# A change to a kernel

A Trainium2 kernel in Tile. Each change is traced through the code before it is run; then its result is given, and at the end why.

## The inputs

From the reference program:

~~~python
D_MODEL = 2048
BATCH = 1
SEQ = 256
DEPTH = 2
N_MIXERS = 2
N_CONV_LAYERS = (DEPTH + 1) // 2
N_SB_LAYERS = DEPTH // 2
N_HEADS = 16
HEAD_DIM = D_MODEL // N_HEADS
CONV_WIDTH = 31
FFN_CONV_WIDTH = 3
D_FF = 5632
BLOCK_Q = 128
RMS_EPS = 1e-6
LN_EPS = 1e-5
kernel_name = "hybrid_conformer_stickbreaking_convffn_adaln"
_drawn_inputs = setup_inputs
def setup_inputs(seed: int = 0) -> dict:
    key = jax.random.key(seed)
    ks = jax.random.split(key, 24)
    D, F = D_MODEL, D_FF
    nrm = jax.random.normal
    f32 = jnp.float32
    return {
        'x': nrm(ks[0], (BATCH, SEQ, D), f32),
        'c': nrm(ks[1], (BATCH, D), f32),
        'mix_norm_g': 1.0 + 0.01 * nrm(ks[2], (DEPTH, D), f32),
        'mix_mod_w': nrm(ks[3], (DEPTH, D, 3 * D), f32) * (0.5 * D ** -0.5),
        'mix_mod_b': 0.01 * nrm(ks[4], (DEPTH, 3 * D), f32),
        'cv_pw1_w': nrm(ks[5], (N_CONV_LAYERS, D, 2 * D), f32) * D ** -0.5,
        'cv_pw1_b': 0.01 * nrm(ks[6], (N_CONV_LAYERS, 2 * D), f32),
        'cv_dw_w': nrm(ks[7], (N_CONV_LAYERS, CONV_WIDTH, D), f32) * CONV_WIDTH ** -0.5,
        'cv_dw_b': 0.01 * nrm(ks[8], (N_CONV_LAYERS, D), f32),
        'cv_ln_g': 1.0 + 0.01 * nrm(ks[9], (N_CONV_LAYERS, D), f32),
        'cv_ln_b': 0.01 * nrm(ks[10], (N_CONV_LAYERS, D), f32),
        'cv_pw2_w': nrm(ks[11], (N_CONV_LAYERS, D, D), f32) * D ** -0.5,
        'cv_pw2_b': 0.01 * nrm(ks[12], (N_CONV_LAYERS, D), f32),
        'sb_qkv_w': nrm(ks[13], (N_SB_LAYERS, D, 3 * D), f32) * D ** -0.5,
        'sb_o_w': nrm(ks[14], (N_SB_LAYERS, D, D), f32) * D ** -0.5,
        'ffn_norm_g': 1.0 + 0.01 * nrm(ks[15], (DEPTH, D), f32),
        'ffn_mod_w': nrm(ks[16], (DEPTH, D, 3 * D), f32) * (0.5 * D ** -0.5),
        'ffn_mod_b': 0.01 * nrm(ks[17], (DEPTH, 3 * D), f32),
        'ffn_up_w': nrm(ks[18], (DEPTH, D, 2 * F), f32) * D ** -0.5,
        'ffn_dw_w': nrm(ks[19], (DEPTH, FFN_CONV_WIDTH, 2 * F), f32) * FFN_CONV_WIDTH ** -0.5,
        'ffn_dw_b': 0.01 * nrm(ks[20], (DEPTH, 2 * F), f32),
        'ffn_down_w': nrm(ks[21], (DEPTH, F, D), f32) * F ** -0.5,
        'final_norm_g': 1.0 + 0.01 * nrm(ks[22], (D,), f32),
    }
def setup_inputs(seed=0):
    import zlib
    import numpy as np
    out = dict(_drawn_inputs(seed))
    spreads = {}
    factors = {'mix_norm_g': 8.0,
     'mix_mod_b': 5.209,
     'cv_pw1_b': 8.0,
     'cv_dw_b': 8.0,
     'cv_ln_g': 8.0,
     'cv_ln_b': 21.606,
     'cv_pw2_b': 8.0,
     'ffn_norm_g': 8.0,
     'ffn_mod_b': 5.09,
     'ffn_dw_b': 8.0,
     'final_norm_g': 32.481}
    for name, (base, spread) in spreads.items():
        noise = np.random.default_rng([zlib.crc32(name.encode()), seed]).standard_normal(out[name].shape)
        drawn = base * np.exp(spread * noise) if base else spread * noise
        out[name] = __import__('jax').numpy.asarray(drawn.astype(out[name].dtype))
    for name, factor in factors.items():
        out[name] = (out[name] * factor).astype(out[name].dtype)
    return out
~~~

## The kernel

This version passes the check below. Parts that the changes do not touch are left out, as marked.

~~~python
import math
from contextlib import ExitStack
import numpy as np
import concourse.bass as bass
import concourse.tile as tile
from concourse import mybir
from concourse._compat import with_exitstack
F32 = mybir.dt.float32
F32R = mybir.dt.float32r
AF = mybir.ActivationFunctionType
ALU = mybir.AluOpType
PSUM = bass.MemoryType.PSUM
P = 128
PB = 8
PW = PB * P
RMS_EPS = 1e-6
LN_EPS = 1e-5
FIRST = 4
STAGGER = 2
POOL_TAPS = 12
POOL_TAPS = (11, 12)
PRODUCTS = 16
HEAD = 16
UBUFS = 9
M0 = 8
MOD_AHEAD = 2
ROWS = 2
RATES = {"pw2": (0.7, 0.0), "up": (0.25, 0.25), "down": (0.4, 0.0), "qk": (0.3, 0.0), "v": (0.3, 0.0),
         "o": (0.3, 0.0), "up00a": (0.0, 0.0), "qk0a": (0.0, 0.0)}
PRIORITY = 100
def plan(nbs, kts, first, stagger=4):
    seq = []
    if first > 1:
        head, nbs = nbs[:first], nbs[first:]
        s = min(stagger, len(kts) // 2)
        seq += [(n, k) for k in kts[:len(kts) - s] for n in head]
        seq += [(n, k) for n in head for k in kts[len(kts) - s:]]
    return seq + [(n, k) for n in nbs for k in kts]
class Cfg:
    def __init__(self, D, T, H, F, CW, FW):
        self.D, self.T, self.H, self.F, self.CW, self.FW = D, T, H, F, CW, FW
        KD = self.KD = D // P
        KF = self.KF = F // P
        self.GH = 4
        self.rows0 = min(ROWS, KD // 4)
        def columns(items):
            cols, n = {}, 0
            for name, k in items:
                cols[name] = (n, n + k)
                n += k
            return cols, n
        items = []
        items += [("mix_g1", KD), ("mix_b1", 3 * KD)]
# ... lines 54 to 78 left out
        GH = self.GH
# ... lines 80 to 93 left out
def hybrid_trunk(ctx: ExitStack, tc: tile.TileContext, cfg: Cfg, io: dict):
    nc = tc.nc
    D, T, H = cfg.D, cfg.T, cfg.H
    KD, KF, CW, FW = cfg.KD, cfg.KF, cfg.CW, cfg.FW
    NT = T // P
    SC = 1.0 / math.sqrt(D // H)
    const = ctx.enter_context(tc.tile_pool(name="const", bufs=1))
    xpool = ctx.enter_context(tc.tile_pool(name="xpool", bufs=1))
    hpool = ctx.enter_context(tc.tile_pool(name="hpool", bufs=1))
    raw_pool = ctx.enter_context(tc.tile_pool(name="raw", bufs=6))
    w_pool = ctx.enter_context(tc.tile_pool(name="wsplit", bufs=4))
    tmp = ctx.enter_context(tc.tile_pool(name="tmp", bufs=2))
    mpool = ctx.enter_context(tc.tile_pool(name="mpool", bufs=3))
    acc = ctx.enter_context(tc.tile_pool(name="acc", bufs=5, space=PSUM))
    aux = ctx.enter_context(tc.tile_pool(name="aux", bufs=1, space=PSUM))
    def psum_acc():
        return acc.tile([P, 512], F32, name="ps")
    def psum_a():
        return aux.tile([P, 512], F32, name="auxa")
    def psum_b():
        return aux.tile([P, 512], F32, name="auxb", bufs=2)
    def t256(name="t", bufs=6):
        return tmp.tile([P, T], F32, name=name, bufs=bufs)
    xall = xpool.tile([P, KD * T], F32, name="x")
    xs = [xall[:, k * T:(k + 1) * T] for k in range(KD)]
    csr = const.tile([P, D], F32, name="csr")
    par = const.tile([P, cfg.ncols], F32, name="par")
    cst = const.tile([P, P + 16], F32, name="cst")
    tri = cst[:, 0:P]
    sel = cst[:, P:P + 16]
    ones_d = const.tile([P, P], F32, name="ones_d")
    nc.vector.memset(ones_d, 1.0 / D)
    ones = const.tile([P, P], F32, name="ones")
    nc.vector.memset(ones, 1.0)
    eps_r = const.tile([P, 1], F32, name="eps_r")
    nc.vector.memset(eps_r, RMS_EPS)
    eps_l = const.tile([P, 1], F32, name="eps_l")
    nc.vector.memset(eps_l, LN_EPS)
    one_c = const.tile([P, 1], F32, name="one_c")
    nc.vector.memset(one_c, 1.0)
    cpar = {}
    def pc(name, i0=0, n=None):
        if name in cfg.ccols:
            t, (a, b) = cpar["t"], cfg.ccols[name]
        else:
            t, (a, b) = par, cfg.cols[name]
        return t[:, a:b] if n is None else t[:, a + i0:a + i0 + n]
    side = []
    fill = []
    pace = {"rate": 0.0, "credit": 0.0, "side": 0.0, "steps": 0.0, "heads": 2}
    def advance(gens, k):
        for g in list(gens[:k]):
            if next(g, "end") == "end":
                gens.remove(g)
    def tick():
        pace["steps"] += pace["side"]
        while pace["steps"] >= 1.0:
            pace["steps"] -= 1.0
            advance(side, pace["heads"])
        pace["credit"] += pace["rate"]
        while pace["credit"] >= 1.0:
            pace["credit"] -= 1.0
            advance(fill, 1)
    def in_order(n0):
        last = {}
        for ins in list(nc.cur_bb.bb.instructions)[n0:]:
            if ins.engine in last:
                tc.add_manual_dep(ins, last[ins.engine].name,
                                  mybir.DependencyInfo(mybir.DependencyClass.NoSync, mybir.DependencyReason.DATA),
                                  reason="in_order")
            if ins.engine in (nc.tensor.engine, nc.vector.engine, nc.scalar.engine, nc.gpsimd.engine):
                last[ins.engine] = ins
    def drain(gens):
        while gens:
            advance(gens, 1)
    stream = [(name, i) for name in cfg.order for i in range(-(-len(cfg.plans[name]) // PB))]
    raws, parts = [], []
    look = {"at": 0, "load": 1, "split": 1}
    def load(src, dst):
        tc.keep_in_program_order(nc.sync.dma_start(dst, src))
    def load_next():
        name, i = stream[len(raws)]
        blocks = cfg.plans[name][i * PB:(i + 1) * PB]
        n = len(blocks) * P
        v = raw_pool.tile([P, PW], F32, name="raw")
        load(io["w_" + name][i, :, :n], v[:, :n])
        raws.append((blocks, v, n))
    def split_next():
        blocks, v, n = raws[len(parts)]
        if stream[len(parts)][0] == "pw1":
            parts.append((blocks, v, None))
            return
        wh = w_pool.tile([P, PW], F32R, name="wh")
        wl = w_pool.tile([P, PW], F32R, name="wl")
        nc.scalar.copy(wh[:, :n], v[:, :n])
        nc.vector.tensor_tensor(wl[:, :n], v[:, :n], wh[:, :n].bitcast(F32), op=ALU.subtract)
        parts.append((blocks, wh, wl))
    def pieces(name):
        for i in range(-(-len(cfg.plans[name]) // PB)):
            at = look["at"]
            assert stream[at] == (name, i)
            look["at"] += 1
            while len(raws) < min(len(stream), at + 1 + look["load"]):
                load_next()
            while len(parts) < min(len(stream), at + 1 + look["split"]):
                split_next()
            yield parts[at]
    def set_rate(name):
        for stem, rate in RATES.items():
            if name.startswith(stem):
                pace["rate"], pace["credit"] = rate
    def gemm(name, xh, xl, done, after=None, width=None, halves=0):
        set_rate(name)
        left, ps, paired = {}, {}, []
        for nb, _ in cfg.plans[name]:
            left[nb] = left.get(nb, 0) + 1
        for blocks, wh, wl in pieces(name):
            for b, (nb, kt) in enumerate(blocks):
                first = nb not in ps
                if first and len(ps) < halves:
                    first = not paired
                    bank = psum_acc() if first else paired.pop()
                    ps[nb] = bank[:, 0:T] if first else bank[:, T:2 * T]
                    if first:
                        paired.append(bank)
                elif first:
                    ps[nb] = psum_acc()[:, :width or T]
                o = ps[nb]
                left[nb] -= 1
                c = slice(b * P, (b + 1) * P)
                nc.tensor.matmul(o, wh[:, c], xh[kt], start=first, stop=False, skip_group_check=halves > 0)
                nc.tensor.matmul(o, wh[:, c], xl[kt], start=False, stop=False, skip_group_check=halves > 0)
                nc.tensor.matmul(o, wl[:, c], xh[kt], start=False, stop=left[nb] == 0, skip_group_check=halves > 0)
                if left[nb] == 0:
                    with tc.high_priority(offset=PRIORITY):
                        done(nb, ps[nb])
            (after or tick)()
    modv = {m: const.tile([P, 3 * KD], F32, name=f"v_{m}") for m in ("mix0", "ffn0", "mix1", "ffn1")}
    mt_at = {"mix0": list(range(2 * KD)), "ffn0": list(range(4 * cfg.rows0, KD)) + list(range(2 * KD, 3 * KD))}
    mr_at = {"mix0": list(range(2 * KD // 4, 3 * KD // 4)),
             "ffn0": list(range(cfg.rows0)) + list(range(KD // 4, 2 * KD // 4))}
    bname = {"mix0": "mix_b0", "ffn0": "ffn_b0", "mix1": "mix_b1", "ffn1": "ffn_b1"}
    gname = {"mix0": "mix_g0", "ffn0": "ffn_g0", "mix1": "mix_g1", "ffn1": "ffn_g1"}
    macc = const.tile([P, 3 * KD], F32, name="macc")
    moda, have = {}, set()
    def mod_load(m, nb):
        v = mpool.tile([P, D], F32, name="mraw")
        load(io["mt_" + m][mt_at[m].index(nb) if m in mt_at else nb], v)
        return v
    def mod_reduce(m, nb, v):
        nc.vector.tensor_tensor_reduce(out=v, in0=v, in1=csr, scale=1.0, scalar=0.0, op0=ALU.mult, op1=ALU.add,
                                       accum_out=macc[:, nb:nb + 1])
    def mod_sum(m, nb, n):
        nc.vector.tensor_tensor(modv[m][:, nb:nb + n], macc[:, nb:nb + n], pc(bname[m], nb, n), op=ALU.add)
    def mod_scale(m, k0, n):
        if m not in moda:
            moda[m] = const.tile([P, KD], F32, name="a_" + m)
        nc.vector.scalar_tensor_tensor(moda[m][:, k0:k0 + n], modv[m][:, KD + k0:KD + k0 + n], 1.0,
                                       pc(gname[m], k0, n), op0=ALU.add, op1=ALU.mult)
    def mod_part(m, part, first=0):
        ahead = []
        for nb in range(part * KD + first, (part + 1) * KD):
            ahead.append((nb, mod_load(m, nb)))
            if len(ahead) > 1:
                mod_reduce(m, *ahead.pop(0))
            yield
        mod_reduce(m, *ahead.pop(0))
        mod_sum(m, part * KD + first, KD - first)
        if part == 1:
            mod_scale(m, 0, KD)
        have.add((m, part))
        yield
    def need(m, *parts):
        while not all((m, p) in have for p in parts):
            advance(fill, 1)
    def gate(m, nb):
        return modv[m][:, 2 * KD + nb:2 * KD + nb + 1]
    def h_tiles(i):
        return [hpool.tile([P, T + 2], F32R, name=f"{n}{i}") for n in ("hh", "hl")]
    def split_act(t, hh, hl, bias=None):
        if bias is None:
            nc.scalar.copy(hh, t)
            nc.vector.tensor_tensor(hl, t, hh.bitcast(F32), op=ALU.subtract)
        else:
            nc.scalar.activation(hh, t, AF.Identity, bias=bias)
            nc.vector.scalar_tensor_tensor(hl, t, bias, hh.bitcast(F32), op0=ALU.add, op1=ALU.subtract)
    class Rms:
        def __init__(self):
            self.n = 0
            self.sum = tmp.tile([P, T], F32, name="sumsq", bufs=1)
        def add(self, x, engine=nc.gpsimd):
            sq = self.sum if self.n == 0 else t256()
            nc.scalar.activation(sq, x, AF.Square)
            self.n += 1
            self.last = sq
            if 1 < self.n < KD:
                engine.tensor_tensor(self.sum, self.sum, sq, op=ALU.add)
        def rstd(self):
            ps = psum_b()
            nc.tensor.matmul(ps[:, :T], ones_d, self.sum, start=True, stop=False)
            nc.tensor.matmul(ps[:, :T], ones_d, self.last, start=False, stop=True)
            return rstd_of(ps, eps_r)
    def act_tables(name):
        tc.keep_in_program_order(nc.scalar.preload_act_table_set(name))
    def rstd_of(ps, eps):
        std = t256()
        nc.scalar.activation(std, ps[:, :T], AF.Sqrt, bias=eps)
        rs = tmp.tile([P, T], F32, name="rstd", bufs=1)
        nc.vector.reciprocal(rs, std)
        return rs
    def modulate_tile(m, kt, rs, pool=False):
        t = t256()
        hh, hl = [v[:, :T] for v in h_tiles(kt)]
        a, b = moda[m][:, kt:kt + 1], modv[m][:, kt:kt + 1]
        if pool:
            nc.gpsimd.tensor_tensor(t, xs[kt], rs, op=ALU.mult)
            nc.scalar.activation(t, t, AF.Identity, bias=b, scale=a)
            split_act(t, hh, hl)
        else:
            nc.vector.scalar_tensor_tensor(t, xs[kt], a, rs, op0=ALU.mult, op1=ALU.mult)
            split_act(t, hh, hl, bias=b)
        return hh, hl
    class Entry:
        def __init__(self, m):
            self.m, self.rms, self.raw, self.h = m, Rms(), {}, {}
            self.rs, self.shifted = None, 0
        def add(self, kt):
            need(self.m, 1)
            self.rms.add(xs[kt])
            a = moda[self.m][:, kt:kt + 1]
            hh, hl = h_tiles(kt)
            nc.scalar.activation(hh[:, :T], xs[kt], AF.Copy, scale=a)
            nc.vector.scalar_tensor_tensor(hl[:, :T], xs[kt], a, hh[:, :T].bitcast(F32), op0=ALU.mult, op1=ALU.subtract)
            self.raw[kt] = hh, hl
            if (self.m, 0) in have:
                self.shift()
        def shift(self):
            for kt in range(self.shifted, len(self.raw)):
                hh, hl = self.raw[kt]
                b = modv[self.m][:, kt:kt + 2]
                nc.scalar.copy(hh[:, T:], b)
                nc.vector.tensor_tensor(hl[:, T:], b, hh[:, T:].bitcast(F32), op=ALU.subtract)
            self.shifted = len(self.raw)
        def product(self, name, done, table=None):
# ... lines 338 to 353 left out
            def scaled(nb, ps):
                b = tmp.tile([P, 2], F32, name="bcol", bufs=4)
                t = t256()
                nc.vector.tensor_copy(b, ps[:, T:T + 2])
                nc.vector.tensor_tensor(t, ps[:, :T], self.rs, op=ALU.mult)
                nc.scalar.activation(t, t, AF.Identity, bias=b[:, 0:1])
                done(nb, t)
            gemm(name, [self.raw[k][0] for k in range(KD)], [self.raw[k][1] for k in range(KD)], scaled, after=after,
                 width=T + 2)
            return [self.h[k][0] for k in range(KD)], [self.h[k][1] for k in range(KD)]
    with ExitStack() as cv:
        cpool = cv.enter_context(tc.tile_pool(name="conv", bufs=1))
        early = ExitStack()
        cpool2 = early.enter_context(tc.tile_pool(name="conv2", bufs=1))
        cpar["t"] = cpool.tile([P, cfg.nccols], F32, name="cpar")
        crow = mpool.tile([P, D], F32, name="mraw")
# ... lines 370 to 374 left out
        for kt in range(KD):
            rms.add(xs[kt], nc.vector)
        for k in range(0, D, 512):
            ps = psum_acc()
            nc.tensor.matmul(ps, ones[0:1, :], crow[0:1, k:k + 512], start=True, stop=True)
            nc.scalar.activation(csr[:, k:k + 512], ps, AF.Silu)
        rs = rms.rstd()
        cs = cpool.tile([P, KD], F32, name="cs")
        nc.scalar.activation(cs, pc("c"), AF.Silu)
        hot = cpool.tile([P, KD, 63], F32, name="hot")
        nc.vector.memset(hot, 0.0)
        nc.vector.tensor_copy(hot[:, :, 31:32], cs.unsqueeze(2))
        rows_of = [("mix0", 2 * KD // 4, KD // 4), ("ffn0", KD // 4, KD // 4), ("ffn0", 0, cfg.rows0)]
        row_chunks = [(m, c0 + i, k0) for m, c0, n in rows_of for i in range(n) for k0 in range(0, KD, 4)]
        row_tiles = []
        def row_tile():
            while row_chunks and len(row_tiles) < 1 + MOD_AHEAD:
                m, c, k0 = row_chunks.pop(0)
                v = mpool.tile([P, 4 * 512], F32, name="mraw")
                load(io["mr_" + m][mr_at[m].index(c), :, k0 * 512:(k0 + 4) * 512], v)
                row_tiles.append(v)
            return row_tiles.pop(0)
        def mod_rows(m, c0, n):
            ps = psum_a()
            for i in range(n):
                for k0 in range(0, KD, 4):
                    v = row_tile()
                    first, last = i == 0 and k0 == 0, i == n - 1 and k0 + 4 >= KD
                    for g in range(4):
                        nc.tensor.matmul(ps[32 * g:32 * g + 32, :], hot[:, k0 + g, 31 - i:63 - i],
                                         v[:, g * 512:(g + 1) * 512], start=first, stop=last,
                                         tile_position=(0, 32 * g))
                    yield
            rows = cpool.tile([P, 512], F32, name="rows")
            nc.scalar.copy(rows, ps)
            yield
            ps2 = psum_a()
            for b in range(4):
                nc.tensor.matmul(ps2[:, b * n:(b + 1) * n], rows[:, b * P:(b + 1) * P], sel[:, :n],
                                 start=True, stop=True)
            o = modv[m][:, c0 * 4:(c0 + n) * 4].rearrange("p (c b) -> p b c", b=4)
            bias = pc(bname[m], c0 * 4, n * 4).rearrange("p (c b) -> p b c", b=4)
            nc.vector.tensor_tensor(o, ps2[:, :4 * n].rearrange("p (b c) -> p b c", b=4), bias, op=ALU.add)
        def mods0():
            yield from mod_rows(*rows_of[0])
            nc.vector.tensor_tensor(gb, modv["mix0"][:, 2 * KD:3 * KD], pc("pw2_b"), op=ALU.mult)
            have.add(("mix0", 2))
            yield
            yield from mod_rows(*rows_of[1])
            mod_scale("ffn0", 0, KD)
            have.add(("ffn0", 1))
            yield
            yield from mod_rows(*rows_of[2])
            yield from mod_part("ffn0", 0, 4 * cfg.rows0)
        gb = cpool.tile([P, KD], F32, name="gb")
        ready = {"k": 0}
        ys = [cpool.tile([P, T], F32, name=f"y{j}") for j in range(KD)]
        for kt in range(KD):
            nc.gpsimd.tensor_tensor(ys[kt], xs[kt], rs, op=ALU.mult)
        hf = [hpool.tile([P, T + 2], F32R, name=f"hh{kt}")[:, :T].bitcast(F32) for kt in range(KD)]
        act_tables("sigmoid_and_others")
        def start_tile():
            kt = ready["k"]
            if kt == KD:
                return
            for nb in (KD + kt, kt):
                mod_reduce("mix0", nb, mod_load("mix0", nb))
                mod_sum("mix0", nb, 1)
            mod_scale("mix0", kt, 1)
            nc.scalar.activation(hf[kt], ys[kt], AF.Identity, bias=modv["mix0"][:, kt:kt + 1],
                                 scale=moda["mix0"][:, kt:kt + 1])
            ready["k"] += 1
        PADW = CW - 1
        us = [cpool2.tile([P, PADW + T], F32, name=f"u{i}") for i in range(UBUFS)]
        for u in us:
            nc.gpsimd.memset(u[:, :PADW], 0.0)
        m1 = cpool2.tile([P, T], F32, name="m1")
        dm = cpool.tile([P, T], F32, name="dm")
        banks, left = {}, {}
        homes = [psum_b, psum_acc, psum_b, psum_a] + [psum_acc] * 4
        def pw1_piece(piece):
            blocks, w, _ = piece
            for b, (nb, kt) in enumerate(blocks):
                j = nb % KD
                first = j not in banks
                if first:
                    banks[j], left[j] = (homes.pop(0) if homes else psum_acc)(), 2 * KD
                left[j] -= 1
                nc.tensor.matmul(banks[j][:, nb // KD * T:(nb // KD + 1) * T], w[:, b * P:(b + 1) * P], hf[kt],
                                 start=first, stop=left[j] == 0, skip_group_check=True)
        def gate_act(j):
            sg = t256()
            nc.scalar.activation(sg, banks[j][:, T:2 * T], AF.Sigmoid, bias=pc("pw1_b", j + KD, 1))
            return sg
        def gate_mul(j, sg):
            nc.vector.scalar_tensor_tensor(us[j % UBUFS][:, PADW:], banks.pop(j)[:, :T], pc("pw1_b", j, 1), sg,
                                           op0=ALU.add, op1=ALU.mult)
        tap = lambda j, k: pc("cdw", j * CW + k, 1)
        conv_ps = {}
        def conv_first(j):
            conv_ps[j] = psum_b()[:, :T]
            nc.scalar.activation(conv_ps[j], us[j % UBUFS][:, PADW:], AF.Identity, bias=pc("cdb", j, 1),
                                 scale=tap(j, PADW))
        def conv_tap(j, k):
            nc.vector.scalar_tensor_tensor(conv_ps[j], us[j % UBUFS][:, k:k + T], tap(j, k), conv_ps[j],
                                           op0=ALU.mult, op1=ALU.add)
        prods = {}
        def conv_prod(j, i):
            pr = hpool.tile([P, T + 2], F32R, name=f"hl{(sum(prods.values())) % PRODUCTS}")[:, :T].bitcast(F32)
            prods[j] = prods.get(j, 0) + 1
            nc.scalar.activation(pr, us[j % UBUFS][:, i:i + T], AF.Copy, scale=tap(j, i))
            return pr
        def conv_sum(j):
            nc.vector.tensor_tensor(ys[j], ys[j], conv_ps.pop(j), op=ALU.add)
        st = {}
        def y_sum(j):
            if j in (0, M0):
                st["b"] = psum_acc()
            nc.tensor.matmul(st["b"][:, :T], ones_d, ys[j], start=j in (0, M0), stop=j in (M0 - 1, KD - 1))
        def first_mean():
            nc.scalar.activation(m1, st["b"][:, :T], AF.Copy, scale=KD / M0)
            nc.vector.tensor_tensor(dm, st["b"][:, :T], m1, op=ALU.subtract)
            st["sq"] = psum_acc()
        def y_centre(j):
            nc.vector.tensor_tensor(ys[j], ys[j], m1, op=ALU.subtract)
        def y_square(j):
            sq = t256()
            nc.scalar.activation(sq, ys[j], AF.Square)
            return sq
        def y_square_sum(j, sq):
            nc.tensor.matmul(st["sq"][:, :T], ones_d, sq, start=j == 0, stop=j == KD - 1)
        start_tile()
        pw1 = pieces("pw1")
        for i in range(KD * HEAD // PB):
            pw1_piece(next(pw1))
            if (i + 1) % (HEAD // PB) == 0:
                start_tile()
        fill.append(mods0())
        look["load"], look["split"] = 5, 3
        load(io["params"], par)
        load(io["consts"], cst)
        here = len(nc.cur_bb.bb.instructions)
        NH = HEAD // 2
        gates_at = {}
        for i in range(NH, KD):
            gates_at.setdefault(min(2 * (i - NH) + 2, i - 1), []).append(i)
        centred, squares, squared = 0, [], []
        sgs = {j: gate_act(j) for j in range(2)}
        for j in range(2):
            gate_mul(j, sgs.pop(j))
        conv_first(0)
        for _ in range(4):
            pw1_piece(next(pw1))
        for c in range(KD):
            np_ = POOL_TAPS[c > M0]
            nd = PADW - np_
            late = gates_at.get(c, [])
            if c == M0 + 1:
                first_mean()
            squared, squares = [(j, y_square(j)) for j in squares], []
            prev = None
            made = 0
            for s in range(nd):
                conv_tap(c, np_ + s)
                while made < min(np_, (s + 1) * np_ // (nd - 4) + 1):
                    pr = conv_prod(c, made)
                    if made == 1:
                        nc.gpsimd.tensor_tensor(ys[c], prev, pr, op=ALU.add)
                    elif made > 1:
                        nc.gpsimd.tensor_tensor(ys[c], ys[c], pr, op=ALU.add)
                    prev = pr
                    made += 1
                if c == 0 and s % 2 == 1 and 2 + s // 2 < NH:
                    j = 2 + s // 2
                    gate_mul(j, gate_act(j))
                if c < KD - 2 and s in (0, nd // 2):
                    pw1_piece(next(pw1))
                if s == 2 or s == nd // 2 + 2 and c % 2 == 0:
                    advance(fill, 1)
                if s == 10 and c > 0:
                    conv_sum(c - 1)
                if s == 12:
                    for j in late:
                        sgs[j] = gate_act(j)
                if s == 15:
                    for j in late:
                        gate_mul(j, sgs.pop(j))
                if s == (16 if c + 1 in late else 11) and c + 1 < KD:
                    conv_first(c + 1)
                if s in (12, 14, 16) and c > M0 and centred < c:
                    y_centre(centred)
                    squares.append(centred)
                    centred += 1
            if c > 0:
                y_sum(c - 1)
            for j, sq in squared:
                y_square_sum(j, sq)
        squared = [(j, y_square(j)) for j in squares]
        conv_sum(KD - 1)
        for j in range(centred, KD):
            y_centre(j)
            squared.append((j, y_square(j)))
        for j, sq in squared[:-1]:
            y_square_sum(j, sq)
        y_sum(KD - 1)
        y_square_sum(*squared[-1])
        act_tables("sqrt_and_others")
        in_order(here)
        for _ in range(8):
            advance(fill, 1)
        nc.vector.tensor_tensor(dm, dm, st["b"][:, :T], op=ALU.add)
        var = t256()
        nc.scalar.activation(var, dm, AF.Square)
        nc.vector.tensor_tensor(var, st["sq"][:, :T], var, op=ALU.subtract)
        rs = rstd_of(var, eps_l)
        act_tables("silu_and_others")
        nc.vector.tensor_tensor(dm, dm, rs, op=ALU.mult)
        early.close()
        zpool = cv.enter_context(tc.tile_pool(name="z", bufs=1))
        zs = []
        for j in range(KD):
            t = t256()
            nc.gpsimd.tensor_tensor(t, ys[j], rs, op=ALU.mult)
            nc.vector.tensor_tensor(t, t, dm, op=ALU.subtract)
            nc.scalar.activation(t, t, AF.Silu, bias=pc("ln_b", j, 1), scale=pc("ln_g", j, 1))
            zs.append([zpool.tile([P, T], F32R, name=f"{n}{j}") for n in ("zh", "zl")])
            split_act(t, *zs[j])
        entry = Entry("ffn0")
        def pw2_done(nb, ps):
            need("mix0", 2)
            t = t256()
            nc.scalar.activation(t, ps[:, :T], AF.Identity, bias=gb[:, nb:nb + 1], scale=gate("mix0", nb))
            nc.vector.tensor_tensor(xs[nb], xs[nb], t, op=ALU.add)
            entry.add(nb)
        act_tables("sqrt_and_others")
        gemm("pw2", [z[0] for z in zs], [z[1] for z in zs], pw2_done, halves=8)
        drain(fill)
    def ffn(i, entry, out):
        m = f"ffn{i}"
        NG = KF // 2 + 1
        with ExitStack() as fs:
            gpool = fs.enter_context(tc.tile_pool(name=f"g{i}", bufs=1))
            gh, gl = [None] * KF, [None] * KF
            pend = {}
            def conv3(ps, nb):
                y = t256()
                w = lambda k: pc(f"fdw{i}", nb * FW + k, 1)
                nc.scalar.activation(y, ps[:, :T], AF.Identity, bias=pc(f"fdb{i}", nb, 1), scale=w(FW - 1))
                for k in range(FW - 1):
                    s = FW - 1 - k
                    nc.vector.scalar_tensor_tensor(y[:, s:], ps[:, :T - s], w(k), y[:, s:],
                                                   op0=ALU.mult, op1=ALU.add)
                return y
            def up_done(nb, ps):
                pend[nb] = conv3(ps, nb)
                j = nb % KF
                if not (j in pend and j + KF in pend):
                    return
                yg, yv = pend.pop(j), pend.pop(j + KF)
                s = t256()
                nc.scalar.activation(s, yg, AF.Silu)
                nc.vector.tensor_tensor(s, s, yv, op=ALU.mult)
                gh[j] = gpool.tile([P, T], F32R, name=f"gh{j % NG}")
                gl[j] = gpool.tile([P, T], F32R, name=f"gl{j % NG}")
                nc.scalar.copy(gh[j], s)
                nc.vector.tensor_tensor(gl[j], s, gh[j].bitcast(F32), op=ALU.subtract)
            def down_done(h):
                def done(nb, ps):
                    nc.vector.scalar_tensor_tensor(xs[nb], ps[:, :T], gate(m, nb), xs[nb],
                                                   op0=ALU.mult, op1=ALU.add)
                    if h == 1 and i == 0:
                        out.add(nb)
                    elif h == 1:
                        out.add(xs[nb])
                        nc.scalar.activation(xs[nb], xs[nb], AF.Copy, scale=pc("fin_g", nb, 1))
                return done
            hh, hl = entry.product(f"up{i}0a", up_done)
            gemm(f"up{i}0b", hh, hl, up_done)
            gemm(f"up{i}1a", hh, hl, up_done)
            need(m, 2)
            gemm(f"down{i}0", gh, gl, down_done(0))
            gemm(f"up{i}1b", hh, hl, up_done)
            act_tables("sqrt_and_others")
            gemm(f"down{i}1", gh, gl, down_done(1))
    def mods1():
        yield from mod_part("ffn0", 2)
        for m, part in (("mix1", 1), ("mix1", 0), ("mix1", 2), ("ffn1", 1), ("ffn1", 0), ("ffn1", 2)):
            yield from mod_part(m, part)
    fill.append(mods1())
    entry1 = Entry("mix1")
    ffn(0, entry, entry1)
    pace["side"] = 1.0
    with ExitStack() as at:
        apool = at.enter_context(tc.tile_pool(name="attn", bufs=1))
        t2 = at.enter_context(tc.tile_pool(name="attn2", bufs=2))
        GH = cfg.GH
        VN = GH * P
        oh, ol = [None] * H, [None] * H
        CO = T + P
        qk, vs = {}, {}
        tri_r = apool.tile([P, P], F32R, name="tri_r")
        nc.scalar.copy(tri_r, tri)
        def attention(h):
# ... lines 678 to 682 left out
            e = t2.tile([P, CO], F32, name="e", bufs=3)
            nc.scalar.activation(e, z, AF.Abs)
            nc.scalar.activation(e, e, AF.Exp, scale=-1.0)
            lg = t2.tile([P, CO], F32, name="lg")
            nc.scalar.activation(lg, e, AF.Ln, bias=one_c)
            mk = t2.tile([P, CO], F32, name="e", bufs=3)
            nc.vector.scalar_tensor_tensor(mk, z, 0.0, lg, op0=ALU.max, op1=ALU.add)
            nc.vector.scalar_tensor_tensor(lg, z, 0.0, lg, op0=ALU.min, op1=ALU.subtract)
            for c0 in (0, T):
                nc.gpsimd.affine_select(out=mk[:, c0:c0 + P], in_=mk[:, c0:c0 + P], pattern=[[1, P]],
                                        compare_op=ALU.is_gt, fill=0.0, base=0, channel_multiplier=-1)
            mh = t2.tile([P, CO], F32R, name="mh", bufs=1)
            ml = t2.tile([P, CO], F32R, name="ml", bufs=1)
            yield
            nc.scalar.copy(mh, mk)
            nc.vector.tensor_tensor(ml, mk, mh.bitcast(F32), op=ALU.subtract)
            yield
            yield
            sp = psum_b()
            nc.tensor.matmul(sp[:, :CO], tri_r, mh, start=True, stop=False)
            nc.tensor.matmul(sp[:, :CO], tri_r, ml, start=False, stop=False)
            nc.tensor.matmul(sp[:, P:T], ones, mk[:, T:CO], start=False, stop=True)
            nc.vector.tensor_tensor(lg, lg, sp[:, :CO], op=ALU.subtract)
            a = t2.tile([P, CO], F32, name="e", bufs=3)
            nc.scalar.activation(a, lg, AF.Exp)
            for c0 in (0, T):
                nc.gpsimd.affine_select(out=a[:, c0:c0 + P], in_=a[:, c0:c0 + P], pattern=[[1, P]],
                                        compare_op=ALU.is_gt, fill=0.0, base=0, channel_multiplier=-1)
            yield
            yield
            op = psum_b()
            nc.tensor.matmul(op[:, 0:P], v[:, 0, vc:vc + P], a[:, 0:P], start=True, stop=True)
            nc.tensor.matmul(op[:, P:T], v[:, 0, vc:vc + P], a[:, P:T], start=True, stop=False)
            nc.tensor.matmul(op[:, P:T], v[:, 1, vc:vc + P], a[:, T:CO], start=False, stop=True)
            oh[h] = apool.tile([P, T], F32R, name=f"oh{h}")
            ol[h] = apool.tile([P, T], F32R, name=f"ol{h}")
            nc.scalar.copy(oh[h], op[:, :T])
            nc.vector.tensor_tensor(ol[h], op[:, :T], oh[h].bitcast(F32), op=ALU.subtract)
        def start_head(h):
            if h in qk and H + h in qk and h // GH in vs:
                side.append(attention(h))
        def qk_done(nb, ps):
            if nb < H:
                t = t2.tile([P, T], F32, name="q", bufs=2)
                nc.scalar.activation(t, ps[:, :T], AF.Copy, scale=SC)
            else:
                t = t2.tile([P, T], F32, name="k", bufs=3)
                nc.vector.tensor_copy(t, ps[:, :T])
            qk[nb] = t
            start_head(nb % H)
        def v_product(g):
# ... lines 734 to 736 left out
            KP = PB // GH
            for blocks, wh, wl in pieces(name):
                for k in range(len(blocks) // GH):
                    kt = blocks[k * GH][1]
                    w = slice(k * VN, (k + 1) * VN)
                    for t in range(NT):
                        xh, xl = hh[kt][:, t * P:(t + 1) * P], hl[kt][:, t * P:(t + 1) * P]
                        o = vps[t][:, :VN]
                        nc.tensor.matmul(o, xh, wh[:, w], start=kt == 0, stop=False)
                        nc.tensor.matmul(o, xh, wl[:, w], start=False, stop=False)
                        nc.tensor.matmul(o, xl, wh[:, w], start=False, stop=kt == KD - 1)
                tick()
            v = t2.tile([P, NT, VN], F32, name="v")
# ... lines 750 to 764 left out
        def o_done(nb, ps):
            nc.vector.scalar_tensor_tensor(xs[nb], ps[:, :T], gate("mix1", nb), xs[nb], op0=ALU.mult, op1=ALU.add)
            entry.add(nb)
# ... lines 768 to 779 left out
def _cols(v):
    return np.ascontiguousarray(np.asarray(v).reshape(-1, P).T)
def _pack(w, seq):
    K, N = w.shape
    w4 = w.reshape(K // P, P, N // P, P)
    n = -(-len(seq) // PB)
    out = np.zeros((n, P, PB, P), np.float32)
    for i, (nb, kt) in enumerate(seq):
        out[i // PB, :, i % PB] = w4[kt, :, nb]
    return out.reshape(n, P, PW)
def _rows(w, n):
    K, N = w.shape
    return np.ascontiguousarray(w.reshape(K // P, P, N // n, n).transpose(2, 1, 0, 3)).reshape(N // n, P, -1)
def layout(inp, H):
    inp = {k: np.asarray(v) for k, v in inp.items()}
    x = inp["x"][0]
    T, D = x.shape
    F = inp["ffn_down_w"].shape[1]
    CW, FW = inp["cv_dw_w"].shape[1], inp["ffn_dw_w"].shape[1]
    cfg = Cfg(D, T, H, F, CW, FW)
    KD, KF = cfg.KD, cfg.KF
    par = np.zeros((P, cfg.ncols), np.float32)
    cpar = np.zeros((P, cfg.nccols), np.float32)
    def put(name, a):
        s, e = cfg.cols[name]
        par[:, s:e] = a
    def cput(name, a):
        s, e = cfg.ccols[name]
        cpar[:, s:e] = a
# ... lines 809 to 861 left out
def build(nc, cfg, arrays):
    io = {k: nc.dram_tensor(f"in_{k}", v.shape, F32, kind="ExternalInput").ap() for k, v in arrays.items()}
    io["out"] = nc.dram_tensor("out_0", (cfg.KD // 2, P, 2 * cfg.T), F32, kind="ExternalOutput").ap()
    with tile.TileContext(nc) as tc:
        hybrid_trunk(tc, cfg, io)
def unpack(cfg, o):
    o = o.reshape(cfg.KD // 2, P, 2, cfg.T).transpose(0, 2, 1, 3).reshape(cfg.D, cfg.T)
    return np.ascontiguousarray(o.T).reshape(1, cfg.T, cfg.D)
N_HEADS = 16
def kernel(**inputs):
    import concourse.bacc as bacc
    from concourse.bass_utils import run_bass_kernel_spmd as run
    cfg, arrays = layout(inputs, N_HEADS)
    nc = bacc.Bacc("TRN2", target_bir_lowering=False, num_devices=1, dynamic_dma_scratch_size=1024)
    build(nc, cfg, arrays)
    r = run(nc, [{f"in_{k}": v for k, v in arrays.items()}], core_ids=[0])
    return unpack(cfg, r.results[0]["out_0"])
~~~

## The check

Each version is built for the chip and then run in the instruction-level simulator with its race detector on. The run must end, and the outputs must be finite and agree with the reference within bounds. A version can fail by a data race, a semaphore race, a deadlock, NaN or inf, wrong values, a read of memory that it has not written, or a refusal by the build. The simulator fills memory that was never written with NaN and refuses most reads of bytes that still belong to an earlier tile. Tile gives a tile its slot at its first write; tiles of one tag take their slots in the order in which the code first writes them, while other ready work may be reordered; a deadlock over slots is found when the kernel is built.

## Change 1, to the kernel above

~~~diff
--- before.py
+++ after.py
@@ -17,9 +17,9 @@
 LN_EPS = 1e-5
 FIRST = 4
 STAGGER = 2
-POOL_TAPS = 12
-POOL_TAPS = (11, 12)
+POOL_TAPS = 11
 PRODUCTS = 16
+SKEW = {"h": (3, 0), "z": (1, 7), "g0": (4, 4), "g1": (2, 6), "o": (0, 3)}
 HEAD = 16
 UBUFS = 9
 M0 = 8
@@ -140,7 +140,7 @@
         return t[:, a:b] if n is None else t[:, a + i0:a + i0 + n]
     side = []
     fill = []
-    pace = {"rate": 0.0, "credit": 0.0, "side": 0.0, "steps": 0.0, "heads": 2}
+    pace = {"rate": 0.0, "credit": 0.0, "side": 0.0, "steps": 0.0, "heads": 2, "fills": 1}
     def advance(gens, k):
         for g in list(gens[:k]):
             if next(g, "end") == "end":
@@ -153,7 +153,7 @@
         pace["credit"] += pace["rate"]
         while pace["credit"] >= 1.0:
             pace["credit"] -= 1.0
-            advance(fill, 1)
+            advance(fill, pace["fills"])
     def in_order(n0):
         last = {}
         for ins in list(nc.cur_bb.bb.instructions)[n0:]:
@@ -250,7 +250,7 @@
             moda[m] = const.tile([P, KD], F32, name="a_" + m)
         nc.vector.scalar_tensor_tensor(moda[m][:, k0:k0 + n], modv[m][:, KD + k0:KD + k0 + n], 1.0,
                                        pc(gname[m], k0, n), op0=ALU.add, op1=ALU.mult)
-    def mod_part(m, part, first=0):
+    def mod_part(m, part, first=0, all_of_it=True):
         ahead = []
         for nb in range(part * KD + first, (part + 1) * KD):
             ahead.append((nb, mod_load(m, nb)))
@@ -261,15 +261,21 @@
         mod_sum(m, part * KD + first, KD - first)
         if part == 1:
             mod_scale(m, 0, KD)
-        have.add((m, part))
+        if all_of_it:
+            have.add((m, part))
         yield
     def need(m, *parts):
         while not all((m, p) in have for p in parts):
             advance(fill, 1)
     def gate(m, nb):
         return modv[m][:, 2 * KD + nb:2 * KD + nb + 1]
+    def h_tile(n, i):
+        pad = SKEW["h"][n == "hl"] if i == KD - 1 else 0
+        return hpool.tile([P, T + 8 + pad * 8], F32R, name=f"{n}{i}")[:, :T + 2]
     def h_tiles(i):
-        return [hpool.tile([P, T + 2], F32R, name=f"{n}{i}") for n in ("hh", "hl")]
+        return [h_tile(n, i) for n in ("hh", "hl")]
+    def skewed(pool, kind, low, name):
+        return pool.tile([P, T + 8 * SKEW[kind][low]], F32R, name=name)[:, :T]
     def split_act(t, hh, hl, bias=None):
         if bias is None:
             nc.scalar.copy(hh, t)
@@ -387,13 +393,13 @@
         rows_of = [("mix0", 2 * KD // 4, KD // 4), ("ffn0", KD // 4, KD // 4), ("ffn0", 0, cfg.rows0)]
         row_chunks = [(m, c0 + i, k0) for m, c0, n in rows_of for i in range(n) for k0 in range(0, KD, 4)]
         row_tiles = []
-        def row_tile():
+        def row_tile(take=True):
             while row_chunks and len(row_tiles) < 1 + MOD_AHEAD:
                 m, c, k0 = row_chunks.pop(0)
                 v = mpool.tile([P, 4 * 512], F32, name="mraw")
                 load(io["mr_" + m][mr_at[m].index(c), :, k0 * 512:(k0 + 4) * 512], v)
                 row_tiles.append(v)
-            return row_tiles.pop(0)
+            return row_tiles.pop(0) if take else None
         def mod_rows(m, c0, n):
             ps = psum_a()
             for i in range(n):
@@ -425,13 +431,12 @@
             have.add(("ffn0", 1))
             yield
             yield from mod_rows(*rows_of[2])
-            yield from mod_part("ffn0", 0, 4 * cfg.rows0)
         gb = cpool.tile([P, KD], F32, name="gb")
         ready = {"k": 0}
         ys = [cpool.tile([P, T], F32, name=f"y{j}") for j in range(KD)]
         for kt in range(KD):
             nc.gpsimd.tensor_tensor(ys[kt], xs[kt], rs, op=ALU.mult)
-        hf = [hpool.tile([P, T + 2], F32R, name=f"hh{kt}")[:, :T].bitcast(F32) for kt in range(KD)]
+        hf = [h_tile("hh", kt)[:, :T].bitcast(F32) for kt in range(KD)]
         act_tables("sigmoid_and_others")
         def start_tile():
             kt = ready["k"]
@@ -470,9 +475,11 @@
             nc.vector.scalar_tensor_tensor(us[j % UBUFS][:, PADW:], banks.pop(j)[:, :T], pc("pw1_b", j, 1), sg,
                                            op0=ALU.add, op1=ALU.mult)
         tap = lambda j, k: pc("cdw", j * CW + k, 1)
-        conv_ps = {}
+        conv_ps, conv_banks = {}, []
         def conv_first(j):
-            conv_ps[j] = psum_b()[:, :T]
+            if len(conv_banks) < 2 and j % 2 == 0:
+                conv_banks.append(psum_b())
+            conv_ps[j] = conv_banks[j // 2 % 2][:, j % 2 * T:(j % 2 + 1) * T]
             nc.scalar.activation(conv_ps[j], us[j % UBUFS][:, PADW:], AF.Identity, bias=pc("cdb", j, 1),
                                  scale=tap(j, PADW))
         def conv_tap(j, k):
@@ -480,7 +487,7 @@
                                            op0=ALU.mult, op1=ALU.add)
         prods = {}
         def conv_prod(j, i):
-            pr = hpool.tile([P, T + 2], F32R, name=f"hl{(sum(prods.values())) % PRODUCTS}")[:, :T].bitcast(F32)
+            pr = h_tile("hl", sum(prods.values()) % PRODUCTS)[:, :T].bitcast(F32)
             prods[j] = prods.get(j, 0) + 1
             nc.scalar.activation(pr, us[j % UBUFS][:, i:i + T], AF.Copy, scale=tap(j, i))
             return pr
@@ -510,11 +517,13 @@
             if (i + 1) % (HEAD // PB) == 0:
                 start_tile()
         fill.append(mods0())
+        row_tile(take=False)
         look["load"], look["split"] = 5, 3
         load(io["params"], par)
         load(io["consts"], cst)
         here = len(nc.cur_bb.bb.instructions)
         NH = HEAD // 2
+        nd = PADW - POOL_TAPS
         gates_at = {}
         for i in range(NH, KD):
             gates_at.setdefault(min(2 * (i - NH) + 2, i - 1), []).append(i)
@@ -525,18 +534,21 @@
         conv_first(0)
         for _ in range(4):
             pw1_piece(next(pw1))
-        for c in range(KD):
-            np_ = POOL_TAPS[c > M0]
-            nd = PADW - np_
+        for c in range(KD + 1):
             late = gates_at.get(c, [])
-            if c == M0 + 1:
+            if c == M0 + 2:
                 first_mean()
             squared, squares = [(j, y_square(j)) for j in squares], []
-            prev = None
+            taps = [(c, s) for s in range(nd - nd // 2)] if c < KD else []
+            if c > 0:
+                old = [(c - 1, s) for s in range(nd - nd // 2, nd)]
+                taps = [t for pair in zip(taps, old + [None]) for t in pair if t] if taps else old
             made = 0
             for s in range(nd):
-                conv_tap(c, np_ + s)
-                while made < min(np_, (s + 1) * np_ // (nd - 4) + 1):
+                if s < len(taps):
+                    j, k = taps[s]
+                    conv_tap(j, POOL_TAPS + k)
+                while c < KD and made < min(POOL_TAPS, (s + 1) * POOL_TAPS // (nd - 4) + 1):
                     pr = conv_prod(c, made)
                     if made == 1:
                         nc.gpsimd.tensor_tensor(ys[c], prev, pr, op=ALU.add)
@@ -549,10 +561,15 @@
                     gate_mul(j, gate_act(j))
                 if c < KD - 2 and s in (0, nd // 2):
                     pw1_piece(next(pw1))
-                if s == 2 or s == nd // 2 + 2 and c % 2 == 0:
+                if c < KD and (s == 2 or s == nd // 2 + 2 and c % 2 == 0):
                     advance(fill, 1)
-                if s == 10 and c > 0:
-                    conv_sum(c - 1)
+                if s == 3 and c > 1:
+                    conv_sum(c - 2)
+                    y_sum(c - 2)
+                if s in (6, 10, 14) and c > M0 + 1 and centred < c - 1:
+                    y_centre(centred)
+                    squares.append(centred)
+                    centred += 1
                 if s == 12:
                     for j in late:
                         sgs[j] = gate_act(j)
@@ -561,27 +578,21 @@
                         gate_mul(j, sgs.pop(j))
                 if s == (16 if c + 1 in late else 11) and c + 1 < KD:
                     conv_first(c + 1)
-                if s in (12, 14, 16) and c > M0 and centred < c:
-                    y_centre(centred)
-                    squares.append(centred)
-                    centred += 1
-            if c > 0:
-                y_sum(c - 1)
             for j, sq in squared:
                 y_square_sum(j, sq)
         squared = [(j, y_square(j)) for j in squares]
         conv_sum(KD - 1)
-        for j in range(centred, KD):
-            y_centre(j)
-            squared.append((j, y_square(j)))
-        for j, sq in squared[:-1]:
+        y_sum(KD - 1)
+        y_centre(KD - 1)
+        squared.append((KD - 1, y_square(KD - 1)))
+        for j, sq in squared:
             y_square_sum(j, sq)
-        y_sum(KD - 1)
-        y_square_sum(*squared[-1])
         act_tables("sqrt_and_others")
         in_order(here)
         for _ in range(8):
             advance(fill, 1)
+        fill.append(mod_part("ffn0", 0, 4 * cfg.rows0, all_of_it=False))
+        pace["fills"] = 2
         nc.vector.tensor_tensor(dm, dm, st["b"][:, :T], op=ALU.add)
         var = t256()
         nc.scalar.activation(var, dm, AF.Square)
@@ -597,7 +608,7 @@
             nc.gpsimd.tensor_tensor(t, ys[j], rs, op=ALU.mult)
             nc.vector.tensor_tensor(t, t, dm, op=ALU.subtract)
             nc.scalar.activation(t, t, AF.Silu, bias=pc("ln_b", j, 1), scale=pc("ln_g", j, 1))
-            zs.append([zpool.tile([P, T], F32R, name=f"{n}{j}") for n in ("zh", "zl")])
+            zs.append([skewed(zpool, "z", n == "zl", f"{n}{j}") for n in ("zh", "zl")])
             split_act(t, *zs[j])
         entry = Entry("ffn0")
         def pw2_done(nb, ps):
@@ -609,6 +620,8 @@
         act_tables("sqrt_and_others")
         gemm("pw2", [z[0] for z in zs], [z[1] for z in zs], pw2_done, halves=8)
         drain(fill)
+        have.add(("ffn0", 0))
+        pace["fills"] = 1
     def ffn(i, entry, out):
         m = f"ffn{i}"
         NG = KF // 2 + 1
@@ -634,8 +647,8 @@
                 s = t256()
                 nc.scalar.activation(s, yg, AF.Silu)
                 nc.vector.tensor_tensor(s, s, yv, op=ALU.mult)
-                gh[j] = gpool.tile([P, T], F32R, name=f"gh{j % NG}")
-                gl[j] = gpool.tile([P, T], F32R, name=f"gl{j % NG}")
+                gh[j] = skewed(gpool, f"g{i}", 0, f"gh{j % NG}")
+                gl[j] = skewed(gpool, f"g{i}", 1, f"gl{j % NG}")
                 nc.scalar.copy(gh[j], s)
                 nc.vector.tensor_tensor(gl[j], s, gh[j].bitcast(F32), op=ALU.subtract)
             def down_done(h):
@@ -714,8 +727,8 @@
             nc.tensor.matmul(op[:, 0:P], v[:, 0, vc:vc + P], a[:, 0:P], start=True, stop=True)
             nc.tensor.matmul(op[:, P:T], v[:, 0, vc:vc + P], a[:, P:T], start=True, stop=False)
             nc.tensor.matmul(op[:, P:T], v[:, 1, vc:vc + P], a[:, T:CO], start=False, stop=True)
-            oh[h] = apool.tile([P, T], F32R, name=f"oh{h}")
-            ol[h] = apool.tile([P, T], F32R, name=f"ol{h}")
+            oh[h] = skewed(apool, "o", 0, f"oh{h}")
+            ol[h] = skewed(apool, "o", 1, f"ol{h}")
             nc.scalar.copy(oh[h], op[:, :T])
             nc.vector.tensor_tensor(ol[h], op[:, :T], oh[h].bitcast(F32), op=ALU.subtract)
         def start_head(h):
~~~

### Trace

1. The hunks in order.
- `POOL_TAPS` becomes the single number 11; `SKEW` is new.
- `pace["fills"]` is how many generators a tick advances.
- `mod_part` gets `all_of_it`.
- `h_tile` and `skewed` allocate padded tiles and return slices (tags hh, hl, zh, zl, gh, gl, oh, ol).
- `row_tile(take=False)` prefetches mraw tiles.
- `mods0` loses its `mod_part`, which becomes a second entry in `fill`.
- `conv_first` keeps two auxb banks and cuts them into halves.
- The convolution loop runs `KD + 1` trips, interleaving the taps of `c` and `c-1`. `conv_sum`, `y_sum` and the centring move.
- `have.add(("ffn0", 0))` now follows `drain(fill)`.

2. Taps. `nd` = 30 - 11 = 19. Trip c takes s = 0..9 of channel c (10 taps) and s = 10..18 of channel c-1 (9 taps). `zip(taps, old + [None])` gives 10 pairs, so 19 taps, matching `range(nd)`. Trip 0 has 10 taps and trip 16 has 9. `conv_tap(j, POOL_TAPS + k)` covers 11..29, `conv_prod` covers 0..10 and `conv_first` covers 30, making all 31. The product count reaches 11 at s = 13. `prev` loses its initial `None`, but `prev = pr` at made = 0 runs before its use at made = 1.

3. PSUM halves: is a half rewritten while live? Channel j takes bank `j // 2 % 2`, half `j % 2`, so j and j+4 share. `conv_first(4)` is in trip 3 at s = 11 or later. `conv_sum(0)` ran in trip 2 at s = 3, after the last taps of channel 0 in trip 1. At the end, `conv_first(15)` is in trip 14 and `conv_sum(11)` in trip 13. The margin holds on each trip.

4. Do ScalarE and VectorE meet in one bank? `conv_first(1)` writes half 1 of bank 0 while taps of channel 0 use half 0. The Trainium skill says colliding accesses of two engines to one bank and quadrant raise an error, even at disjoint columns. Here both halves belong to one tile, and Tile orders same-bank pairs of two engines within a tensor. No collision is left.

5. auxb slots. The first two go to pw1 banks 0 and 2. `conv_banks[0]` is first written in `conv_first(0)`, after `gate_mul(0)`. `conv_banks[1]` is first written in trip 1, after `gate_mul(2)` in trip 0 at s = 1. Nothing printed in the loop needs a third; `mod_rows` uses auxa. `conv_tap` multiplies SBUF and adds one PSUM operand, which is legal for VectorE.

6. acc has five slots. The unprinted pw1 plan leaves exact order open; by the gate schedule, 4 pieces per channel, channel 8 comes before the loop and 9..15 start in trips 0, 2, ..., 12. At trip 10 live banks are 12, 13, 14 and the second `st["b"]`; `first_mean` has read the first one before s = 0. `st["sq"]` is first written at the end of trip 11, when 12 is gone. Trip 12 holds 13, 14, 15, b and sq: five. All fit.

7. Mean and squares. `first_mean` in trip 10 follows `y_sum(7)` in trip 9 (stop at M0-1). `y_sum(8)` restarts in trip 10 at s = 3. Centring: trips 10..13 do 0-2, 3-5, 6-8, 9-11; the guard `centred < c - 1` gives 12 in trip 14, 13 in 15, 14 in 16. In trip 16 `conv_sum(14)` and `y_sum(14)` at s = 3 precede s = 6. After the loop, channel 15 alone remains to be summed and centred, and the squares of channels 14 and 15 to be taken and summed, exactly what the tail does. Square sums start at 0 and stop at 15, each once, and each channel is summed uncentred before being centred.

8. us ring of 9. `gate_mul(9)` in trip 4 overwrites `us[0]`, whose last tap is now in trip 1. Channel 15 goes into `us[6]` in trip 14; channel 6 ended in trip 7. `conv_first(15)` is at s = 16, after the gate at s = 15.

9. h tiles. Each (name, index) has a fixed size: 264 columns, `hh15` 288. Slices cover T + 2, so `hh[:, T:]` is still two columns, written by `shift`. Readers of the other skewed tiles see `[:, :T]`, which `split_act` or the copy and subtract write fully. Padding is never read.

10. h grows 96 bytes (`hh15` alone; padded to 32 bytes, the other h tiles already took 1056), z grows 16 * (32 + 224) = 4096, each g set 23 * 256 = 5888, o 1536. Parameter column counts are left out in part, so no exact total can be formed. Estimating them, the convolution tail with z is about 214.2 kB before and 218.4 kB after, against 229376 bytes less the small `dynamic_dma_scratch_size=1024`. About 10 kB appears to remain; the FFN phase is lower still.

11. The shift of ffn0. `Entry.add` now never sees `("ffn0", 0)` during pw2; does something depend on it there? `product` is partly left out. Count the old order: `mods0` needed 18 + 18 + 9 + 9 = 54 advances to record it. The loop gave 16 + 8 = 24, then 8, and pw2 has 32 pieces at 0.7, so 22, the last on the tick after the final piece. The old flag was therefore also set after the last `add`, leaving every shift to `product`. The new version reaches `product` in the same state, with the flag set after `drain(fill)`.

12. mraw, three slots, now shared by two interleaved generators. After 32 advances 30 row chunks are consumed and two tiles, B and C, wait. First tick: D loads into the free slot, B is multiplied, and `mod_load` X takes B's slot. Second tick: `row_tile` traces load E while C, D and X are live, before C's matmul is traced. Can this lock? Loads keep program order on the sync queue, so E blocks Y and later weights. C's matmul needs C (loaded), `hot` and its auxa bank, nothing behind E. X's reduction needs X, `csr` and `macc`. Both lie after `in_order(here)`, so neither is bound behind E; ready work can be scheduled first, freeing C for E and then X for Y. No cycle forms, though a slot wait on later-traced work is new.

13. Prefetch and columns. `row_tile(take=False)` loads three tiles after the last `start_tile`; their slots free on already traced reductions. The first `row_tile()` then loads none and pops the oldest. `mod_part("ffn0", 0, 8)` writes columns 8..15 and `rows_of[2]` writes 0..7, disjoint, both finished by the drain within `cv`.

14. Weighing: arithmetic, halves, rings and order all close. The riskiest new access is load E into mraw in step 12, closed by `nc.tensor.matmul(... v[:, g * 512:(g + 1) * 512] ...)`, which depends on nothing behind that load. Space and the unprinted `product` leave some doubt. The forecast is a pass.

Verdict before the run: it passes the check (chance of passing: 85 in 100).

### Result

The version passed the check. It also gave the right result on a Trainium2 chip.

## Why change 1 passed

A near version read memory that it had not written, or went out of bounds:

~~~text
RuntimeError: Attempt to read data for sbuf tensor v_ffn0_97 (id: 16) accessed memory that's uninitialized
~~~

From that version to this one:

~~~diff
--- before.py
+++ after.py
@@ -251,5 +251,5 @@
         nc.vector.scalar_tensor_tensor(moda[m][:, k0:k0 + n], modv[m][:, KD + k0:KD + k0 + n], 1.0,
                                        pc(gname[m], k0, n), op0=ALU.add, op1=ALU.mult)
-    def mod_part(m, part, first=0):
+    def mod_part(m, part, first=0, all_of_it=True):
         ahead = []
         for nb in range(part * KD + first, (part + 1) * KD):
@@ -262,5 +262,6 @@
         if part == 1:
             mod_scale(m, 0, KD)
-        have.add((m, part))
+        if all_of_it:
+            have.add((m, part))
         yield
     def need(m, *parts):
@@ -591,5 +592,5 @@
         for _ in range(8):
             advance(fill, 1)
-        fill.append(mod_part("ffn0", 0, 4 * cfg.rows0))
+        fill.append(mod_part("ffn0", 0, 4 * cfg.rows0, all_of_it=False))
         pace["fills"] = 2
         nc.vector.tensor_tensor(dm, dm, st["b"][:, :T], op=ALU.add)
@@ -620,4 +621,5 @@
         gemm("pw2", [z[0] for z in zs], [z[1] for z in zs], pw2_done, halves=8)
         drain(fill)
+        have.add(("ffn0", 0))
         pace["fills"] = 1
     def ffn(i, entry, out):
~~~

The easiest place to break is `shift()`: it reads `modv[self.m][:, kt:kt + 2]` as soon as `("ffn0", 0)` is in `have`. Two generators now fill that part: `mods0` writes columns 0..7 through `rows_of[2]`, and `mod_part("ffn0", 0, 8)` writes 8..15.

In the near version `mod_part` ran `have.add((m, part))` alone, when its own columns were done. After the 32 advances before pw2, `pace["fills"] = 2` steps both generators together. `mod_part` sets the flag on its 9th advance, when `mods0` is at 32 + 9 = 41. Columns 0..7 are written only on advance 46 of `mods0` (18 + 18 + 9 yields, then the final add). An `entry.add` in between shifts from unwritten columns. The message names `v_ffn0_97`, the `modv` tile, as uninitialized; which pw2 block read it is not certain, since the plan is not printed, but the first `shift()` starts at `kt` = 0 and so reads columns 0 and 1.

`all_of_it=False` withholds the flag, and `have.add(("ffn0", 0))` stands after `drain(fill)`, when both writers have been issued. The deciding rule comes from code and message: a readiness flag must follow every writer of what it covers. The version also gave the right result on the chip.

The trace in hindsight. The forecast was right. Step 11 decided it: the flag is set after `drain(fill)`, so no shift happens during pw2. Step 13 adds that columns 0..7 and 8..15 are disjoint and both finished by the drain. Its count of 54 (18 + 18 + 9 + 9) recounts correctly, as does 32 + 22.

No step that the verdict rests on is found false, but three remarks do not hold as written. Step 5 calls pw1 banks 0 and 2 the first two in auxb; `rms.rstd()` took an auxb tile before them, and its reader is traced earlier, so nothing changes. Step 6's "All fit" skips trip 0: by its own schedule and the order of `homes`, channels 4 to 9 would hold six acc banks in trace order at s = 0, so the first matmul of channel 9 waits for `gate_mul(4)` at s = 5, on which no later matmul bears. The version before has the same wait, so the slot wait on later-traced work that step 12 calls new is new for mraw only. The trace did not ask what an earlier flag would read, and named the `mraw` load of step 12 as the riskiest access instead of `shift()`.

Step 10's totals are estimates from left-out parameter columns. Steps 5, 6 and 11 lean on unprinted plans, and step 11 on the partly left-out `product`. The pass settles the space doubt and the build's slot-deadlock doubt.

To carry over. When a change splits the writing of one tile between two interleaved generators, count the advances each needs and check that the flag its readers test is set only after the slower one has written its columns.
